# A change to a kernel

A Trainium2 kernel in raw Bass. Each change is traced through the code before it is run; then its result is given, and at the end why.

## The inputs

From the reference program:

~~~python
D_MODEL = 1024
BATCH = 1
SEQ = 256
DEPTH = 1
D_MIX = D_MODEL
N_GROUPS = 4
GROUP_W = D_MIX // N_GROUPS
A_HEADS = 4
A_QK_DIM = GROUP_W // A_HEADS // 2
A_V_DIM = 2 * A_QK_DIM
B_HEADS = 4
B_HEAD_DIM = GROUP_W // B_HEADS
MOBA_BLOCK = 256
MOBA_TOPK = 3
C_HEADS = 4
C_V_DIM = GROUP_W // C_HEADS
C_K_DIM = C_V_DIM // 2
GLA_RANK = 16
GLA_TAU = 16.0
GLA_CHUNK = 64
D_WIDTH = GROUP_W
D_BLOCKS = 4
D_BLOCK_DIM = D_WIDTH // D_BLOCKS
CONV_W = 4
LRU_C = 8.0
N_EXPERTS = 32
TOP_K = 4
D_FF = D_MODEL
SWIGLU_ALPHA = 1.702
SWIGLU_LIMIT = 7.0
MOE_BLOCK = 128
Q_BLOCK = 128
EPS = 1e-6
A_Q = A_HEADS * 2 * A_QK_DIM
A_K = A_HEADS * 2 * A_QK_DIM
A_V = A_HEADS * A_V_DIM
B_Q = GROUP_W
B_K = GROUP_W
B_V = GROUP_W
C_Q = C_HEADS * C_K_DIM
C_K = C_HEADS * C_K_DIM
C_V = C_HEADS * C_V_DIM
C_G = GLA_RANK
C_R = C_HEADS * C_V_DIM
D_X = D_WIDTH
D_G = D_WIDTH
D_IN = A_Q + A_K + A_V + B_Q + B_K + B_V + C_Q + C_K + C_V + C_G + C_R + D_X + D_G
DEPTH_2 = 2
SSD_EXPAND = 2
def setup_inputs(seed=0):
    out = dict(first_inputs(seed))
    for name, value in second_inputs(seed + 1).items():
        if name != "x":
            out[name + "_2"] = value
    return out
def setup_inputs(seed=0):
    import zlib
    import numpy as np
    out = dict(_drawn_inputs(seed))
    spreads = {}
    factors = {'a_q_gain': 4.051,
     'a_k_gain': 4.673,
     'a_lam_k1': 3.68,
     'a_lam_q2': 200.0,
     'a_out_gain': 3.04,
     'b_q_gain': 8.0,
     'b_k_gain': 8.0,
     'c_b_g': 3.78,
     'c_out_gain': 4.027,
     'd_conv_b': 2.675,
     'd_b_a': 30.257,
     'd_b_x': 8.0,
     'router_b': 2.974,
     'exp_b_up': 8.0,
     'exp_b_down': 8.0,
     'ffn1_post_g_2': 3.593,
     'mix_post_g_2': 2.726,
     'ssd_d_2': 4.616,
     'ssd_norm_g_2': 3.051,
     's5_lambda_re_2': 64.0,
     's5_lambda_im_2': 24.496,
     's5_b_re_2': 34.368,
     's5_b_im_2': 35.064,
     's5_c_re_2': 34.488,
     's5_c_im_2': 34.488,
     's5_log_step_2': 25.68,
     'ffn2_pre_g_2': 4.119,
     'ffn2_post_g_2': 16.505}
    for name, (base, spread) in spreads.items():
        noise = np.random.default_rng([zlib.crc32(name.encode()), seed]).standard_normal(out[name].shape)
        drawn = base * np.exp(spread * noise) if base else spread * noise
        out[name] = __import__('jax').numpy.asarray(drawn.astype(out[name].dtype))
    for name, factor in factors.items():
        out[name] = (out[name] * factor).astype(out[name].dtype)
    return out
~~~

## The kernel

This version passes the check below. Parts that the changes do not touch are left out, as marked.

~~~python
from contextlib import ExitStack
import concourse.bass as bass
from concourse import mybir
P = 128
D = 1024
TOK = 256
TT = TOK // P
KT = D // P
W = 256
SLOTS = 6
TILES12 = 12 // SLOTS
NE = 32
# ... lines 13 to 52 left out
def build(nc, a, out, upto=99):
    ctx = ExitStack()
    with ctx:
        def sb(name, shape, dt=F32):
            return ctx.enter_context(nc.sbuf_tensor(name, shape, dt))
# ... lines 58 to 85 left out
        with ExitStack() as second:
            def alias(name, n, dt=F32):
                return second.enter_context(nc.sbuf_tensor(name, [P, n], dt))
# ... lines 89 to 94 left out
        u_upper = sb("u_upper", [P, 2048], F32R)
# ... lines 96 to 102 left out
        ps = ctx.enter_context(nc.psum_tensor("ps", [P, 8, 512], F32))
# ... lines 104 to 116 left out
        def bank(b, *shape):
            v = ps[:, b, :]
# ... lines 119 to 341 left out
        y_ps = ps[:, 0:4, :].rearrange("p (t h) n -> p t (h n)", t=TT)
# ... lines 343 to 365 left out
        def post_norm_dve(dve, p):
            dve.wait_ge(sem("post_gain_in"), (p + 1) * 16)
            for t in range(TT):
                if t:
                    for h in range(2):
                        c = slice(512 * h, 512 * h + 512)
# ... lines 372 to 405 left out
                        ins.then_inc(sem("x_strip"), 1)
        def turned(eng, n, k):
            eng.wait_ge(sem("x_strip"), KT // 2 * n + k // 2 + 1)
# ... lines 409 to 424 left out
        def feature_tile(pe, T, rnd, b, rhs, part=None, strip=None):
            landed(pe, T, rnd)
            w = wcols(T)
            for m in range(2):
                for k in range(KT):
                    if strip and m == 0:
                        strip(k)
                    ins = nc.tensor.matmul(bank(b, 2, TOK)[:, m, :], w[:, k, m * P:(m + 1) * P], rhs[:, k, :],
                                           start=(k == 0 and (part is None or (part == 0 and m == 0))),
                                           stop=(k == KT - 1 and part != 0),
                                           skip_group_check=part is not None)
# ... lines 436 to 439 left out
        MWH = [w_lower[:, 0:2048], w_lower[:, 4096:6144]]
        MWL = [w_lower[:, 2048:4096], u_lower[:, 0:2048]]
# ... lines 442 to 450 left out
        def split_feature_tile(pe, s, T, rnd, b, uh, ul, part=None):
            multiplied(pe, T, rnd)
            wh, wl = (w[s % 2].rearrange("p (k n) -> p k n", n=W) for w in (MWH, MWL))
            for m in range(2):
                c = slice(m * P, m * P + P)
                for k in range(KT):
                    ins = passes_mm(bank(b, 2, TOK)[:, m, :], wh[:, k, c], wl[:, k, c], uh[:, k, :], ul[:, k, :],
# ... lines 458 to 460 left out
        def split_token_tile(pe, s, T, rnd, outs, uh, ul, last, counts):
            multiplied(pe, T, rnd)
            wh, wl = (w[s % 2].rearrange("p (k n) -> p k n", n=W) for w in (MWH, MWL))
            for t, ks in ((0, range(6)), (1, range(6)), (0, (6, 7)), (1, (6, 7))) if counts else (
# ... lines 465 to 467 left out
                ts = slice(t * P, t * P + P)
                for k in ks:
                    ins = passes_mm(outs[t], wh[:, k, :], wl[:, k, :], uh[:, k, ts], ul[:, k, ts], False,
# ... lines 471 to 484 left out
        def constants(pool):
# ... lines 486 to 501 left out
            for i in range(4):
                r = slice(32 * i, 32 * i + 32)
# ... lines 504 to 507 left out
            for i in range(2):
                r = slice(64 * i, 64 * i + 64)
# ... lines 510 to 544 left out
        def small_loads_1(pool):
# ... lines 546 to 574 left out
            for wi, name in enumerate(("d_w_a", "d_w_x")):
                for b in range(4):
                    r = slice(64 * (b % 2), 64 * (b % 2) + 64)
# ... lines 578 to 631 left out
        def mod_slice(pe, T, b, k):
# ... lines 633 to 638 left out
            for q in range(4):
                ins = nc.tensor.matmul(bank(b, 512)[32 * q:32 * q + 1, :], small[:, 8 + k:9 + k],
                                       w[:, 512 * q:512 * q + 512], start=(k == 0), stop=(k == KT - 1),
                                       skip_group_check=True)
            ins.then_inc(e_used if T is None else w_used, 1)
        def mod_rows_copy(act, n, b, T):
# ... lines 645 to 647 left out
            for q in range(4):
                r = slice(32 * q, 32 * q + 1)
# ... lines 650 to 657 left out
        def gate_spread(pe, n, q0, b0, b1):
            for h, b in enumerate((b0, b1)):
                r = slice(32 * (q0 + h), 32 * (q0 + h) + 1)
# ... lines 661 to 698 left out
        def feature(pe, n, b, strip=None):
            feature_tile(pe, T_WIN1 + n, 0, b, uT, strip=strip)
        def token(pe, n, b):
            token_tile(pe, T_WIN1 + NF + n, 0, [bank(b, 2, W)[:, t, :] for t in range(TT)], uT)
        def win1_pe(pe):
# ... lines 704 to 726 left out
            for h in range(4):
                for c in range(NCK):
                    cs = slice(64 * c, 64 * c + 64)
# ... lines 730 to 744 left out
            for c in range(3):
                r = slice(64 * (c % 2), 64 * (c % 2) + 64)
# ... lines 747 to 752 left out
        def gla_out_pe(pe):
            pe.wait_ge(sem("gla_step"), 4)
            pe.wait_ge(sem("act_gates"), 2)
            for hp in range(2):
                o = bank((4, 7)[hp], TOK)
                for h in (2 * hp, 2 * hp + 1):
                    for t in range(2):
                        nc.tensor.matmul(o[64 * (h % 2):64 * (h % 2) + 64, t * P:(t + 1) * P],
                                         V_tok[:, 2, t, 64 * h:64 * h + 64], attS[:, t, h, :],
                                         start=(t == 0), stop=False, skip_group_check=True)
                for c in range(1, NCK):
                    cs = slice(64 * c, 64 * c + 64)
                    ins = nc.tensor.matmul(o[:, cs],
                                           SBD[:, c - 1, 2 * hp:2 * hp + 2, :].rearrange("p h e -> p (h e)"),
                                           QE[:, 0, cs], start=False, stop=(c == NCK - 1), skip_group_check=True)
# ... lines 768 to 830 left out
        def win1_act(act):
# ... lines 832 to 869 left out
            nc.scalar.activation(SQ.rearrange("p a b -> p (a b)"), ps[:, 0:4, :].rearrange("p a b -> p (a b)"),
# ... lines 871 to 896 left out
        def qk_norm_dve(dve):
# ... lines 898 to 900 left out
            for n, g in enumerate(("a_q_gain", "a_k_gain", "b_q_gain", "b_k_gain")):
                t = slice(2 * n, 2 * n + 2)
# ... lines 903 to 910 left out
        def attention_pe(pe):
            pe.wait_ge(sem("qk_ready"), 1)
            pe.wait_ge(sem("v_tok"), 3)
            def scores(r):
                for i in range(4):
                    rows, qt, kt = ((slice(32 * i, 32 * i + 32), r, 2 + r) if r < 2 else
                                    (slice(64 * (i % 2), 64 * (i % 2) + 64), 4 + i // 2, 6 + i // 2))
# ... lines 918 to 948 left out
            for h in range(8):
                j, hh = h // 4, h % 4
                o = bank(j, 2, TOK)[64 * (h % 2):64 * (h % 2) + 64, hh // 2, :]
                v = slice(64 * hh, 64 * hh + 64)
                nc.tensor.matmul(o, V_tok[:, j, 0, v], WT[:, h, 0:TOK], start=True, stop=False,
                                 skip_group_check=True)
                ins = nc.tensor.matmul(o[:, P:TOK], V_tok[:, j, 1, v], WT[:, h, TOK:384], start=False,
                                       stop=True, skip_group_check=True)
# ... lines 957 to 964 left out
        def attention_dve(dve):
            def read(r):
# ... lines 967 to 971 left out
                nc.vector.tensor_tensor(S[:, :, 0:P], ps[:, 0:4, 0:P], mask, ALU.add)
                nc.vector.tensor_copy(S[:, :, P:TOK], ps[:, 0:4, P:TOK])
                nc.vector.tensor_tensor(S[:, :, TOK:384], ps[:, 0:4, TOK:384], mask, ALU.add).then_inc(
# ... lines 975 to 983 left out
            for r in range(3):
# ... lines 985 to 994 left out
                for q, c in ((0, slice(0, P)), (1, slice(P, 384))):
# ... lines 996 to 1004 left out
                nc.vector.tensor_copy(WT[:, h0:h0 + n, :].rearrange("p a b -> p (a b)"),
                                      ps[:, 4:7, :].rearrange("p a b -> p (a b)")[:, 0:384 * n]).then_inc(
# ... lines 1007 to 1024 left out
        def attention_act(act):
            for r in range(3):
# ... lines 1027 to 1029 left out
                for q, c in ((0, slice(0, P)), (1, slice(P, 384))):
# ... lines 1031 to 1069 left out
        def gla_inner_dve(dve):
# ... lines 1071 to 1073 left out
            for par in range(2):
                r = slice(64 * par, 64 * par + 64)
# ... lines 1076 to 1120 left out
        def wout1_pe(pe):
# ... lines 1122 to 1124 left out
            for ks in (range(2, KT), range(2)):
# ... lines 1126 to 1130 left out
                for t in range(TT):
                    for k in ks:
                        ins = nc.tensor.matmul(bank(2 * t, 2, W)[:, 0, :], yT[:, k, t * P:(t + 1) * P], w[:, k, :],
                                               start=(k == 2), stop=(k == 1), skip_group_check=True)
# ... lines 1135 to 1173 left out
        def moe_small_loads(pool):
            pool.wait_ge(sem("mod_gained"), 1)
            by_half = a["exp_b_up"][0].rearrange("e (g h n) -> h e g n", g=2, h=2)
            for q in range(4):
                r, h = slice(32 * q, 32 * q + 32), q // 2
# ... lines 1179 to 1206 left out
        def router_act(act):
# ... lines 1208 to 1210 left out
            for t in range(TT):
                ins = nc.scalar.activation(xn[:, t, :].rearrange("p (k r) -> p k r", k=KT),
                                           ps[:, 4 + 2 * t:6 + 2 * t, :].rearrange("p a b -> p (a b)").rearrange(
                                               "p (r k) -> p k r", k=KT), ACT.Copy)
            ins.then_inc(sem("h_rows"), 1)
        def router_dve(dve):
# ... lines 1217 to 1233 left out
            for h in range(2):
                lo = slice(64 * h + 32, 64 * h + 64)
# ... lines 1236 to 1319 left out
        def passes_mm(out_, wh, wl, xh, xl, w_is_lhs, start, stop, skip):
            for n, (w_, x_) in enumerate(((wh, xh), (wh, xl), (wl, xh))):
                ins = nc.tensor.matmul(out_, w_ if w_is_lhs else x_, x_ if w_is_lhs else w_,
                                       start=start and n == 0, stop=stop and n == 2, skip_group_check=skip)
# ... lines 1324 to 1342 left out
        def experts_pe(pe):
# ... lines 1344 to 1349 left out
            def up_slice(w, k):
                for g, b in ((0, B_GATE), (1, B_LIN)):
                    for h in range(2):
                        cs = slice(D * g + HALF * h, D * g + HALF * h + HALF)
                        ins = nc.tensor.matmul(ps[BT * h:BT * h + BT, b, :], xe[:, k, :], w[:, cs], start=False,
                                               stop=(k == KT - 1), skip_group_check=True)
# ... lines 1356 to 1358 left out
            def down_slice(w, c):
                for j in range(2):
                    for h in range(2):
                        ins = nc.tensor.matmul(ps[BT * h:BT * h + BT, B_PICK, :], hidden_t[:, 2 * (c % 2) + j, c // 2, :],
                                               w[:, j, HALF * h:HALF * h + HALF], start=False,
                                               stop=(c == 3 and j == 1), skip_group_check=True)
                return ins
            def put_back(stop):
                for t in range(TT):
                    for h in range(2):
                        half = slice(BT * h, BT * h + BT)
                        ins = nc.tensor.matmul(ps[:, 2 * t + h, :], scat[half, t * P:(t + 1) * P], y_sb[half, :],
                                               start=False, stop=stop, skip_group_check=True)
# ... lines 1372 to 1376 left out
            for q in range(4):
                nc.tensor.matmul(ps[:, q, 0:1], ident[:], zero, start=True, stop=False, skip_group_check=True)
            def block(b, loads, odd):
                pe.wait_ge(sem("picked_read"), b + 1)
                pe.wait_ge(sem("bias_ready"), b + 1)
                for g in range(2):
                    nc.tensor.matmul(bank((B_GATE, B_LIN)[g], HALF), pick_bias, b_parts[:, g, :], start=True, stop=False,
                                     skip_group_check=True)
# ... lines 1385 to 1409 left out
                nc.tensor.matmul(bank(B_PICK, HALF), pick_bias, b_parts[:, 2, :], start=True, stop=False,
                                 skip_group_check=True)
# ... lines 1412 to 1444 left out
        def experts_dve(dve):
# ... lines 1446 to 1455 left out
            choose(slice(0, 1))
            choose_bias(slice(0, 1))
# ... lines 1458 to 1502 left out
        cols = view(32832, 16, 32)
        cos_t = [view(8192 + 2048 * k, 4, 2, TC) for k in range(2)]
        sin_t = [view(9216 + 2048 * k, 4, 2, TC) for k in range(2)]
        atab = [ffn_buf[:, 1024 * k:1024 * k + 1024].rearrange("p (o q t) -> p o q t", o=4, q=2) for k in range(2)]
        direct = view(33344, 8, 32)
        pair_mats = view(14336, 8, 4, P)
        pair_B, pair_C = [pair_mats[:, :, v, :] for v in range(2)], [pair_mats[:, :, 2 + v, :] for v in range(2)]
        def layer_loads(pool, li):
            dma = pool.dma_start
            s = sem("stage_in")
            pool.wait_ge(sem("stage_used"), li + 1)
            pool.sem_inc(sem("slots_taken"), 1)
            for name, src, n in (("ffn1_pre_g", "ffn1_pre_g_2", 8), ("mix_pre_g", "mix_pre_g_2", 8),
                                 ("ffn2_pre_g", "ffn2_pre_g_2", 8), ("conv_b", "ssd_conv_b_2", 24),
                                 ("norm_g", "ssd_norm_g_2", 16), ("s5_d", "s5_d_2", 8)):
                dma(stage_a[V2[name]:V2[name] + n, :],
                    a[src][li, :].rearrange("(r p) -> r p", p=P)).then_inc(s, 16)
            dma(stage_a[V2["lam_re"]:V2["lam_re"] + 32, :],
                a["s5_lambda_re_2"][li].rearrange("(j g) n -> j (g n)", g=2)).then_inc(s, 16)
            dma(stage_b[0:96, :], a["ssd_conv_w_2"][li].rearrange("k (r p) -> (k r) p", p=P)).then_inc(s, 16)
            dma(stage_b[96:128, :], a["s5_lambda_im_2"][li].rearrange("(j g) n -> j (g n)", g=2)).then_inc(s, 16)
            at = 0
            for name in ("ssd_dt_bias_2", "ssd_a_log_2", "ssd_d_2", "s5_log_step_2"):
                n = a[name].shape[1]
                dma(stage_c[:, at:at + n], bcast(a[name][bass.ds(li, 1), :])).then_inc(s, 16)
                at += n
            post_gain_load(pool, li * 3, a["ffn1_post_g_2"][bass.ds(li, 1), :])
            pool.wait_ge(sem("b_zeroed"), li + 1)
            pool.sem_inc(sem("slots_taken"), 1)
            s = sem("s5_in")
            dma(w_dt, a["w_in_2"][li, :, DT2:DT2 + 32].rearrange("(k p) n -> p k n", p=P)).then_inc(s, 16)
            for v, name in enumerate(("s5_c_re_2", "s5_c_im_2")):
                src = a[name][li].rearrange("(T q) c n -> (q c) T n", q=8)
                for half in range(2):
                    dma(C_nat[v][:, :, half, :], src).then_inc(s, 16)
            for v, name in enumerate(("s5_b_re_2", "s5_b_im_2")):
                src = a[name][li].rearrange("(j g) n c -> g n j c", g=2)
                for g in range(2):
                    dma(B_nat[v][64 * g:64 * g + 64, :, 16 * g:16 * g + 16], src[g]).then_inc(s, 16)
            post_gain_load(pool, li * 3 + 1, a["mix_post_g_2"][bass.ds(li, 1), :])
            post_gain_load(pool, li * 3 + 2, a["ffn2_post_g_2"][bass.ds(li, 1), :])
        STAGE_IN = 16 * 13
        S5_IN = 16 * 9
        def post_gain_load(pool, p, src):
            if not isinstance(p, int):
                pool.wait_ge(sem("x_new"), p + 3)
                pool.sem_inc(sem("slots_taken"), 1)
            pool.dma_start(post_gain[:], bcast(src)).then_inc(sem("post_gain_in"), 16)
        def layer_start_pe(pe, li):
            pe.wait_ge(sem("stage_in"), (li + 1) * STAGE_IN)
            nc.tensor.transpose(bank(6, P)[:, 0:NV2A], stage_a[0:NV2A, :], ident[0:NV2A, 0:NV2A])
            nc.tensor.transpose(bank(7, P), stage_b, ident[:]).then_inc(sem("vec_turned"), 1)
        def layer_start_dve(dve, li):
            dve.wait_ge(sem("vec_turned"), li + 2)
            nc.vector.tensor_copy(vec2[:, 0:NV2A], bank(6, P)[:, 0:NV2A])
            nc.vector.tensor_copy(vec2[:, NV2A:NV2], bank(7, P)).then_inc(sem("vec_copied"), 1)
        def layer_vectors_dve(dve, li):
            dve.wait_ge(sem("stage_in"), (li + 1) * STAGE_IN)
            nc.vector.tensor_copy(dt_bias, stage_c[:, 0:32])
            for g in range(2):
                r = slice(64 * g, 64 * g + 64)
                nc.vector.tensor_copy(skip_d[r, :], stage_c[r, 64 + g:96:2])
                nc.vector.tensor_copy(step[r, :], stage_c[r, 96 + g:160:2])
            nc.vector.memset(B_nat[1], 0.0)
            nc.vector.memset(B_nat[0], 0.0).then_inc(sem("b_zeroed"), 1)
            dve.wait_ge(sem("a_exp"), li + 1)
            nc.vector.tensor_scalar(a_neg, a_neg, -1.0, None, ALU.mult)
            nc.vector.memset(small[:, 254:255], 0.0).then_inc(sem("stage_used"), 1)
        def layer_start_act(act, li):
            act.wait_ge(sem("stage_in"), (li + 1) * STAGE_IN)
            nc.scalar.activation(a_neg, stage_c[:, 32:64], ACT.Exp).then_inc(sem("a_exp"), 1)
        FFN_LOOPS = (NCH - 1) // 4
        NT = 3 * NCH
        WH = [w_upper[:, 2048 * k:2048 * k + 2048] for k in range(3)]
        WL = [w_lower[:, 2048 * k:2048 * k + 2048] for k in range(3)]
        U2 = view(0, KT, 2, TOK, of=u_both)
        UH, UL = U2[:, :, 0, :], U2[:, :, 1, :]
        HH, HL = (view(1024 * k, 2, 2, W, of=hidden_parts) for k in range(2))
        rest = view(27712, 2, 2, W)
        def ffn_up_pe(pe, T, T0, rnd, b, strip=None):
# ... lines 1583 to 1598 stand in the diff
            pe.wait_ge(sem("hidden_parts"), count)
            k3 = (T - T0) % 3
            wh, wl = (w[k3].rearrange("p (j n) -> p j n", n=D) for w in (WH, WL))
            def half(j, t, hs_=(0, 1)):
                ts = slice(t * P, t * P + P)
                for h in hs_:
                    hs = slice(512 * h, 512 * h + 512)
                    ins = passes_mm(ps[:, 2 * t + h, :], wh[:, j, hs], wl[:, j, hs], HH[:, par, j, ts],
                                    HL[:, par, j, ts], False, False, last and j == 1, True)
                return ins
            if last:
                for t in range(TT):
                    for h in range(2):
                        for j in range(2):
                            ins = half(j, t, (h,))
                        if t == 0 and h == 1 or t == 1 and h == 0:
                            ins.then_inc(sem("y_half"), 1)
            else:
                for j in range(2):
                    for t in range(TT):
                        ins = half(j, t)
            ins.then_inc(sem("tile_mm"), 1)
        def ffn_chunks(eng, T0, r, body):
            with eng.Fori(0, FFN_LOOPS) as i:
                for c in range(4):
                    body(i * 4 + c, c, r + i * TILES12, False)
            for c in range(4 * FFN_LOOPS, NCH):
                body(c, c, r, c + 1 == NCH)
        def ffn_pe(pe, T0, r, nf):
            def strip(k):
                pe.wait_ge(sem("u_parts"), nf * KT + max(k + 1, 2))
            ffn_up_pe(pe, T0, T0, r, 4, strip)
            ffn_up_pe(pe, T0 + 1, T0, r, 6)
            for b in range(4):
                nc.tensor.matmul(ps[:, b, 0:1], ident[:], zero, start=True, stop=False, skip_group_check=True)
            def chunk(c, c4, rnd, last):
                if not last:
                    pe.wait_ge(sem("ffn_sums"), nf * 2 * NCH + 2 * c + 1)
                    ffn_up_pe(pe, T0 + 2 + 3 * c4, T0, rnd, 4)
                    pe.wait_ge(sem("ffn_sums"), nf * 2 * NCH + 2 * c + 2)
                    ffn_up_pe(pe, T0 + 3 + 3 * c4, T0, rnd, 6)
                ffn_down_pe(pe, T0 + 3 * c4 + (2 if last else 4), T0, rnd, nf * NCH + c + 1, c4 % 2, last)
            ffn_chunks(pe, T0, r, chunk)
        def ffn_first_upper(act, T0, r):
            landed(act, T0, r)
            nc.scalar.activation(WH[0], ring[:, T0 % SLOTS, :], ACT.Copy).then_inc(sem("tile_upper"), 1)
        def ffn_first_lower(dve, T0, r, nf):
            dve.wait_ge(sem("tile_upper"), nf * NT + 1)
            nc.vector.tensor_tensor(WL[0], ring[:, T0 % SLOTS, :], WH[0].bitcast(F32), ALU.subtract).then_inc(w_used, 1)
        def ffn_act(act, T0, r, nf, n, gain, extra=None):
            def upper(idx, c_idx, T, rnd):
                landed(act, T, rnd)
                if c_idx is not None:
                    act.wait_ge(sem("tile_mm"), nf * NT + c_idx - 1)
                nc.scalar.activation(WH[idx % 3], ring[:, T % SLOTS, :], ACT.Copy).then_inc(sem("tile_upper"), 1)
            for k in range(KT):
                src = turned(act, n, k)
                nc.scalar.activation(UH[:, k, :], src, ACT.Identity, bias=zero, scale=gain(k)).then_inc(
                    sem("u_upper"), 1)
            upper(1, None, T0 + 1, r)
            if extra:
                extra()
            def copy_rest(up):
                nc.scalar.activation(rest[:, up, :, :], ps[:, 4 + 2 * up:6 + 2 * up, TOK:2 * TOK], ACT.Copy).then_inc(
                    sem("ffn_rest"), 1)
            act.wait_ge(sem("tile_mm"), nf * NT + 2)
            copy_rest(0)
            def chunk(c, c4, rnd, last):
                first = 3 * c + 2
                upper(2, first, T0 + 2 + 3 * c4, rnd)
                act.wait_ge(sem("ffn_sums"), nf * 2 * NCH + 2 * c + 1)
                g = gated[:, c4 % 2, :, :]
                nc.scalar.activation(g, g, ACT.Silu).then_inc(sem("ffn_silu"), 1)
                if not last:
                    upper(3, first + 1, T0 + 3 + 3 * c4, rnd)
                act.wait_ge(sem("tile_mm"), nf * NT + 3 * c + (2 if c4 else 3))
                copy_rest(1)
                act.wait_ge(sem("ffn_hidden"), nf * NCH + c + 1)
                nc.scalar.activation(HH[:, c4 % 2, :, :], hidden[:, c4 % 2, :, :], ACT.Copy).then_inc(
                    sem("hidden_upper"), 1)
                if not last:
                    upper(4, first + 2, T0 + 4 + 3 * c4, rnd)
# ... lines 1681 to 1683 left out
        def ffn_dve(dve, T0, r, nf, n, gain, extra=None):
            v = nc.vector
            def lower(idx, count, T):
                dve.wait_ge(sem("tile_upper"), nf * NT + count + 1)
                v.tensor_tensor(WL[idx % 3], ring[:, T % SLOTS, :], WH[idx % 3].bitcast(F32), ALU.subtract
                                ).then_inc(w_used, 1)
            for k in range(KT):
                src = turned(dve, n, k)
                dve.wait_ge(sem("u_upper"), nf * KT + k // 2 * 2 + 2)
                v.scalar_tensor_tensor(out=UL[:, k, :], in0=src, scalar=gain(k), in1=UH[:, k, :].bitcast(F32),
                                       op0=ALU.mult, op1=ALU.subtract).then_inc(sem("u_parts"), 1)
            lower(1, 1, T0 + 1)
            if extra:
                extra()
            def sums(n, up, dst):
                dve.wait_ge(sem("ffn_rest"), nf * 2 * NCH + n)
                v.tensor_tensor(dst, ps[:, 4 + 2 * up:6 + 2 * up, 0:TOK], rest[:, up, :, :], ALU.add).then_inc(
                    sem("ffn_sums"), 1)
            sums(1, 0, gated[:, 0, :, :])
            def chunk(c, c4, rnd, last):
                first, par = 3 * c + 2, c4 % 2
                lower(2, first, T0 + 2 + 3 * c4)
                if not last:
                    lower(3, first + 1, T0 + 3 + 3 * c4)
# ... lines 1708 to 1716 left out
                if not last:
                    lower(4, first + 2, T0 + 4 + 3 * c4)
# ... lines 1719 to 1721 left out
        def u5_pe(pe, li, r):
            def strip(k):
                u_strip(pe, li + 2, k)
            for n in range(4):
                feature_tile(pe, L_U5 + n, r, n, uT, strip=strip if n == 0 else None)
# ... lines 1727 to 1865 left out
        def s5_direct_pe(pe):
            for T in range(8):
                for v in range(2):
                    for o in range(4):
                        j = slice(32 * o, 32 * o + 32)
                        ins = nc.tensor.matmul(bank(4, 8, 32)[j, T, :], B_nat[v][:, 4 * T + o, :], C_T[v][:, T, j],
                                               start=(v == 0), stop=(v == 1), skip_group_check=True)
# ... lines 1873 to 1884 left out
        def s5_in_mm(pe, li, g):
            for v in range(2):
                for q in range(2):
                    T = 2 * g + q
                    for e in range(2):
                        for o in range(4):
                            r = slice(32 * o, 32 * o + 32)
                            ins = nc.tensor.matmul(bank(o, 2, 2, TC)[:, v, q, :], (pair_B, B_T)[e][v][r, T, :],
                                                   u5[r, T, e, :], start=(e == 0), stop=(e == 1),
                                                   skip_group_check=True)
            ins.then_inc(sem("s5_bu"), 1)
        def s5_out_mm(pe, li, g):
            parts = [work[k] for k in UNIT[g][2]]
            for q in range(2):
                T = 2 * g + q
                y = bank(4 + g % 2, 2, 2, TC)
                for k in range(4):
                    for o in range(4):
                        j = slice(32 * o, 32 * o + 32)
                        nc.tensor.matmul(y[j, q, 1, :], C_T[k // 2][:, T, j], parts[k][:, o, q, :],
                                         start=(k == 0), stop=(k == 3), skip_group_check=True)
                for o in range(4):
                    j = slice(32 * o, 32 * o + 32)
                    nc.tensor.matmul(y[j, q, 0, :], direct[j, T, :], u5[j, T, 0, :], start=True, stop=False,
                                     skip_group_check=True)
                for k in range(4):
                    for o in range(4):
                        j = slice(32 * o, 32 * o + 32)
                        ins = nc.tensor.matmul(y[j, q, 0, 1:], pair_C[k // 2][:, T, j], parts[k][:, o, q, 0:TC - 1],
                                               start=False, stop=(k == 3), skip_group_check=True)
# ... lines 1915 to 1963 left out
        def s5_dve(dve, li):
# ... lines 1965 to 1977 left out
            for g in range(UNITS):
# ... lines 1979 to 1985 left out
                bu_r = ps[:, 0:4, 0:2 * TC].rearrange("p o (q t) -> p o q t", q=2)
                bu_i = ps[:, 0:4, 2 * TC:4 * TC].rearrange("p o (q t) -> p o q t", q=2)
# ... lines 1988 to 2158 left out
        def ssd_pe(pe, li, r):
# ... lines 2160 to 2165 left out
            for q in range(4):
                o = bank(4, TOK)[32 * q:32 * q + 32, :]
                nc.tensor.matmul(o, adt[:, 0, :], tri[:], start=True, stop=False, skip_group_check=True)
                ins = nc.tensor.matmul(o[:, P:TOK], adt[:, 1, :], tri[:, 0:P], start=False, stop=True,
                                       skip_group_check=True)
# ... lines 2171 to 2189 left out
            for u in range(9):
# ... lines 2191 to 2206 left out
                if u:
# ... lines 2208 to 2211 left out
                    for i in range(4):
# ... lines 2213 to 2215 left out
                        nc.tensor.matmul(o, Xtok[:, 0, 64 * h:64 * h + 64], M[:, i, 0:TOK], start=True, stop=False,
                                         skip_group_check=True)
                        ins = nc.tensor.matmul(o[:, P:TOK], Xtok[:, 1, 64 * h:64 * h + 64], M[:, i, TOK:384],
                                               start=False, stop=True, skip_group_check=True)
# ... lines 2220 to 2224 left out
            for i, (n, half) in enumerate(BA_ORDER):
# ... lines 2226 to 2229 left out
                h = slice(8 * half, 8 * half + 8)
# ... lines 2231 to 2235 left out
        def ssd_dve(dve, li, r):
# ... lines 2237 to 2274 left out
            def lower(g):
                h = slice(4 * g, 4 * g + 4)
                lower_parts(dve, li, 3 + g, AL[:, h, :], z[:, h, :], AH[:, h, :]).then_inc(sem("mix_parts"), 1)
            for u in range(8):
# ... lines 2279 to 2297 left out
                if u in (5, 7):
                    lower((u - 5) // 2)
# ... lines 2300 to 2302 left out
            lower(2)
# ... lines 2304 to 2310 left out
            lower(3)
            for i, (n, half) in enumerate(BA_ORDER):
                t = slice(2 * n, 2 * n + 2)
# ... lines 2314 to 2330 left out
        def ssd_act(act, li, r):
            act.wait_ge(sem("acum_mm"), li + 1)
            nc.scalar.activation(sum_parts, bank(4, TOK), ACT.Copy).then_inc(sem("sum_upper"), 1)
            def square(u):
                act.wait_ge(sem("ya_part"), li * 8 + u + 1)
                f = slice(2 * u, 2 * u + 2)
# ... lines 2337 to 2340 left out
            def upper(g):
                act.wait_ge(sem("ya_ready"), li * 4 + g + 1)
                h = slice(4 * g, 4 * g + 4)
                nc.scalar.activation(AH[:, h, :], z[:, h, :], ACT.Copy).then_inc(sem("mix_upper"), 1)
            for u in range(8):
# ... lines 2346 to 2362 left out
                if u in (5, 7):
                    upper((u - 5) // 2)
# ... lines 2365 to 2368 left out
            upper(2)
            split_upper(act, li, S_BA + 1, L_BA + 1, r)
            root(3)
            upper(3)
            def merged_upper(n):
                act.wait_ge(sem("merged"), li * 4 + n + 1)
                t = slice(2 * n, 2 * n + 2)
# ... lines 2376 to 2532 left out
~~~

## The check

Each version is built for the chip and then run in the instruction-level simulator with its race detector on. The run must end, and the outputs must be finite and agree with the reference within bounds. A version can fail by a data race, a semaphore race, a deadlock, NaN or inf, wrong values, a read of memory that it has not written, or a refusal by the build. The simulator fills memory that was never written with NaN and refuses most reads of bytes that still belong to an earlier tile. The race detector takes semaphore waits and drains, with what follows from them, as order. Queue order serves between TensorE's matmuls and transposes, except in the row-tile case below; on another engine it does not order a compute instruction's write after an earlier compute instruction's read, whatever the distance. It also counts as data races, when nothing orders them, two engines on one PSUM bank and 32-partition quadrant, reads included; two matmuls from different row tiles of one tiling mode into one bank and quadrant; and two Pool instructions in which different Q7 cores both read or both write the same 16 partitions, the cores being counted from each operand's start partition. A wait on an engine's compute instruction covers its earlier compute instructions. Most reads of SBUF or PSUM bytes last written under another tensor's name are refused, padding included.

## Change 1, to the kernel above

~~~diff
--- before.py
+++ after.py
@@ -1583,16 +1583,16 @@
             multiplied(pe, T, rnd)
             k3 = (T - T0) % 3
             wh, wl = (w[k3].rearrange("p (k n) -> p k n", n=W) for w in (WH, WL))
-            for m in range(2):
-                c = slice(m * P, m * P + P)
-                both = ps[:, b + m, :]
-                for k in range(KT):
-                    if strip and m == 0:
-                        strip(k)
-                    nc.tensor.matmul(both, wh[:, k, c], U2[:, k, :, :].rearrange("p a b -> p (a b)"), start=(k == 0),
-                                     stop=False, skip_group_check=True)
-                    ins = nc.tensor.matmul(both[:, 0:TOK], wl[:, k, c], UH[:, k, :], start=False, stop=(k == KT - 1),
-                                           skip_group_check=True)
+            for k in range(KT):
+                if strip:
+                    strip(k)
+                for m in range(2):
+                    nc.tensor.matmul(ps[:, b + m, :], wh[:, k, m * P:m * P + P],
+                                     U2[:, k, :, :].rearrange("p a b -> p (a b)"), start=(k == 0), stop=False,
+                                     skip_group_check=True)
+                for m in range(2):
+                    ins = nc.tensor.matmul(ps[:, b + m, 0:TOK], wl[:, k, m * P:m * P + P], UH[:, k, :], start=False,
+                                           stop=(k == KT - 1), skip_group_check=True)
             ins.then_inc(sem("tile_mm"), 1)
         def ffn_down_pe(pe, T, T0, rnd, count, par, last):
             multiplied(pe, T, rnd)
~~~

### Trace

1. The diff has one hunk, in the body of `ffn_up_pe`.
   - The loop nest changes from `m` outside `k` to `k` outside `m`.
   - `both = ps[:, b + m, :]` and `c` are written out in place.
   - `strip(k)` loses its `m == 0` condition and runs once for each `k`.
   - For each `k` the four matmuls become: two wide ones (banks `b`, `b+1`), then two narrow ones (the same banks, columns 0:256).
   - Touched: PSUM banks 4 and 5 (`b=4`) or 6 and 7 (`b=6`), `WH`, `WL`, `U2`, `UH`, and the semaphores `u_parts` (waited) and `tile_mm` (incremented once).

2. Shapes and operands. `wh[:, k, m * P:m * P + P]` is 128 columns, the same slice as the old `c`. The moving operand `U2[:, k, :, :]` is 2 x 256 = 512 fp32-sized elements, and the output `ps[:, b + m, :]` is 512 fp32, one bank. The narrow matmul reads 256 columns and writes 256. No operand is new, no buffer grows and no dtype changes. This closes.

3. Do two accumulation groups open at once disturb each other? For `b=4` at k=0 the issue order is:
   - bank 4, `start=True`
   - bank 5, `start=True`
   - bank 4, columns 0:256, `start=False`
   - bank 5, columns 0:256, `start=False`

   The Trainium skill's PSUM page says that a first matmul clears the bits of the one 2 KiB bank holding its output. Bank 5's start therefore leaves bank 4's bits alone. At k=1 to 7 all four accumulate, and k=7 ends each bank's group with the narrow matmul, `stop=True`. Each bank gets 8 wide and 8 narrow contributions, as before. Per bank the order is still wide k, narrow k, so the arithmetic is unchanged.

4. The end signal. `ins` after the loops is the k=7, m=1 narrow matmul, the last issued, and `ins.then_inc(sem("tile_mm"), 1)` sits after both loops. The PSUM page says that matmuls complete in program order, so the increment covers bank `b` as well as bank `b+1`. The readers, `copy_rest` (after `tile_mm`) and `sums` (after `ffn_rest`), keep their counts. There is no semaphore effect here.

5. Steady-state reuse of the banks. In `chunk` the first up tile runs after `pe.wait_ge(sem("ffn_sums"), nf * 2 * NCH + 2 * c + 1)`. For c=0 that is count 1, from `sums(1, 0, ...)`, which reads `ps[:, 4:6, 0:TOK]`; it itself follows `ffn_rest` 1, the ACT read of banks 4 and 5. Both banks are therefore released before the call. The second tile waits for count 2, which the same pattern ties to banks 6 and 7. Writing both banks early is harmless in these calls, because they pass no `strip` and their wait covers both banks. The middle and last trips have the same form.

6. The first call is `ffn_up_pe(pe, T0, T0, r, 4, strip)`. Its only waits are the weight wait and `pe.wait_ge(sem("u_parts"), nf * KT + max(k + 1, 2))`. With nf=0 the counts needed are 2, 2, 3, 4, 5, 6, 7, 8 for k=0 to 7.
   - Old order: bank 4 is first written at `u_parts` 2. Bank 5 is first written only after the whole m=0 pass, which contains the wait for 8.
   - New order: bank 5 is first written at k=0, at `u_parts` 2.

   The order of bank 5's first write after strips 2 to 7 has been lost. Question: does anything still use bank 5 while those strips are being made?

7. What the strips read. `ffn_act` does `src = turned(act, n, k)` and writes `UH[:, k, :]`. `ffn_dve` does the same with `turned(dve, n, k)`, waits for `u_upper` at `nf * KT + k // 2 * 2 + 2`, and writes `UL[:, k, :]` with an increment of `u_parts`. `turned` waits for `x_strip` at `KT // 2 * n + k // 2 + 1`, so strips arrive in four pairs. A pair is 2 x 256 fp32 = 2 KiB per partition, exactly one PSUM bank, and eight strips fill four banks. The lines of `turned` that name the bank are left out.

8. What the printed waits say about those banks. DVE waits for ACT to finish both strips of a pair before it reads either. That is the guard needed when two engines read one PSUM bank, so the pair sits in one bank.

   PE's `max(k + 1, 2)` raises only the k=0 wait, from 1 to 2. The k=0 matmuls read `U2[:, 0]`, for which `u_parts` 1 would do. The additional strip matters only if the bank written at k=0, bank 4, is the bank holding strips 0 and 1. With the strips in banks 0 to 3 the `max` would have no purpose.

   Pair 0 is therefore inferred to be in bank 4, and the four pairs in banks 4 to 7, with pair 1 (strips 2 and 3) in bank 5. In the old code this is safe: bank 4 waits for strips 0 and 1, while banks 5, 6 and 7 wait for all eight.

9. The new order on that layout. When `u_parts` reaches 2, DVE has finished strips 0 and 1 and ACT has finished at least those. PE then issues the wide matmul to bank 4 and next the m=1 wide matmul with `start=True` to bank 5. ACT may be reading strip 2 or 3 from bank 5, and DVE has still to read both: its strip 2 read comes after the increment that released PE. No wait holds PE for `u_parts` 4 before bank 5; that count comes only at k=3. This is a TensorE write unordered with ACT and DVE reads of the same bytes, and a bank conflict on all four quadrants. If the write lands first, strips 2 and 3 are also corrupted.

10. Could another order save bank 5? The transposes run on PE earlier in the queue, so they precede the matmul, but they order only the writes. `landed` and `multiplied` concern the weight tiles. `tile_upper` and `w_used` for tile T0 come from `ffn_first_upper` and `ffn_first_lower`, which touch `WH[0]` and `WL[0]` and read no strips. Nothing printed ties bank 5 to the readers of strips 2 and 3.

11. Deadlock. PE's waits at k=1 to 7 come from ACT and DVE, whose strips depend on `x_strip`, earlier in PE's queue. The wait values are the same and run once each, so no cycle arises.

12. Weighing. The accumulation groups, the signal and the chunk loop all close. The strip call does not: bank 5 is written after two strips where it previously followed eight, and the `max(k + 1, 2)` guard covers one bank only. The bank assignment is inferred from that guard because `turned` is left out. On it, the first `ffn_pe` call gives a write against unordered reads in bank 5, which the race detector should report before any value is compared. The forecast is a data race.

Verdict before the run: it fails with a data race (chance of passing: 13 in 100).

### Result

The version failed with a data race.

~~~text
PsumBankConflict: PSUM bank conflict (core 0): PE WRITE(ps) and the earlier Activation READ(ps) both use PSUM bank 5, partitions 0-31, and nothing orders them: the earlier instruction is Activation instruction #262 and engine PE is only synchronized with Activation instructions through #260.
Prior Instruction I-1900 : ACT Activation wait:S[x_strip]>=10 out=[dt.float32r@u_both_set+1536:[[4096, 128], [1, 256]]] in=[dt.float32@ps_set+2816:[[4096, 128], [1, 256]], dt.float32@small_set+253:[[256, 128], [1, 1]], dt.float32@vec2_set+3:[[232, 128], [1, 1]], 0] func=ActivationFunctionType.Identity  update:S[u_upper]++1
Current Instruction I-7798 :  PE Matmult out=[dt.float32@ps_set+2560:[[4096, 128], [1, 512]]] in=[dt.float32r@u_both_set:[[4096, 128], [1, 512]], dt.float32r@w_upper_set+128:[[6144, 128], [1, 128]]] start_tensor_calc=True stop_tensor_calc=False tile_size=(128, 128) tile_position=(0, 0) 
~~~

## Trying a fix

Step 9 found this: the message's PE write at ps_set+2560 opens bank 5, and Activation #262 reads strip 3 at ps_set+2816. PE knows Activation only through #260. The k=0 wait must cover strips 0 to 3, so `u_parts` must reach 4.

~~~diff
--- before.py
+++ after.py
@@ -1627,5 +1627,5 @@
         def ffn_pe(pe, T0, r, nf):
             def strip(k):
-                pe.wait_ge(sem("u_parts"), nf * KT + max(k + 1, 2))
+                pe.wait_ge(sem("u_parts"), nf * KT + max(k + 1, 4))
             ffn_up_pe(pe, T0, T0, r, 4, strip)
             ffn_up_pe(pe, T0 + 1, T0, r, 6)
~~~

At `u_parts` 4 DVE has read strips 0 to 3, and its wait for `u_upper` 4 puts the ACT reads before that, so banks 4 and 5 are free. Banks 6 and 7 follow the wait for 8 at k=7. No deadlock is expected: the old nest also waited for 8 here, and both strip producers run without this call. A fault in left-out lines remains a small risk. Chance of passing: 95 in 100.

The patched version passed the check.

The run confirms that the wait for `u_parts` 4 orders bank 5's first write after the reads of the strips in that bank, and the check reports no second fault; the patched version was not run on a chip. The patch cures the fault and keeps the interchange. It holds bank 4's k=0 matmuls for two more strips, where a wait before the m=1 wide matmul would also serve, untested. That strips 0 to 2 lie in banks 4 and 5, and strips 4 to 7 outside them, rests on left-out lines of `turned`; the pass agrees with it.

## Why change 1 failed

The rule is that two engines may not use one PSUM bank and 32-partition quadrant unordered, reads included; it is in the check and on the Trainium skill's PSUM page. Before the change, the whole m=0 pass, whose last wait asks for 8, stood before bank 5's first write. The page reports an error status and wrong read data for a TensorE write that overlaps such a read, so it can harm a chip (not run).

The trace in hindsight. The forecast was right, by the reported cause. Steps 6 to 9 decided it. Step 8 placed the pairs by inference from `max(k + 1, 2)`, since `turned` is left out; the message confirms only strip 3, in the upper half of bank 5. Step 5's closing sentence is inexact: under `if not last:` the last trip of `chunk` issues no up tile at all, so it has no write to banks 4 to 7 to check.

Step 5 also does not treat the prologue call `ffn_up_pe(pe, T0 + 1, T0, r, 6)`. It closes because the strip call before it has already waited for 8. The patched version keeps the new order in every call of `ffn_up_pe`, and its pass supports step 3, and step 5 for the trips that issue up tiles, in the simulator. Step 10's view of PE's earlier transposes rested on lines left out.

To carry over. When a reordering moves the first write to a PSUM bank earlier, list the waits that used to precede that write, and check that every earlier read or write of the same bank and 32-partition quadrant by another engine is still ordered before it.
